# A change to a kernel

A Trainium2 kernel in Tile. Each change is traced through the code before it is run; then its result is given, and at the end why.

## The inputs

From the reference program:

~~~python
D_MODEL = 1024
BATCH = 1
SEQ = 256
DEPTH = 2
BLOCK = 128
HEAD_DIM = 64
N_HEADS_FOX = 16
N_HEADS_DIL = 16
WIDTH_FOX = N_HEADS_FOX * HEAD_DIM
WIDTH_DIL = N_HEADS_DIL * HEAD_DIM
DIL_PATTERNS = ((128, 1), (512, 4), (2048, 16))
N_HEADS_RET = 4
RET_QK_DIM = 256
RET_V_DIM = 512
RET_CHUNK = 128
ROT_BASE = 10000.0
EPS = 1e-6
NEG = -1e30
N_EVEN = (DEPTH + 1) // 2
N_ODD = DEPTH // 2
EVEN_IN = 4 * WIDTH_FOX + N_HEADS_FOX + 4 * WIDTH_DIL
EVEN_MIX = WIDTH_FOX + WIDTH_DIL
ODD_IN = 2 * N_HEADS_RET * RET_QK_DIM + 2 * N_HEADS_RET * RET_V_DIM
ODD_MIX = N_HEADS_RET * RET_V_DIM
f32 = jnp.float32
N_HEADS = 8
N_KV = 2
HPG = N_HEADS // N_KV
ATTN_W = N_HEADS * HEAD_DIM
KV_W = N_KV * HEAD_DIM
CONV_CH = D_MODEL - ATTN_W
CONV_W = 3
D_MIX = ATTN_W + CONV_CH
CMP_BLOCK = 32
CMP_STRIDE = 16
CMP_HIDDEN = 256
SEL_BLOCK = 64
SEL_TOPN = 16
WINDOW = 512
WIN_QBLOCK = 128
SEL_QCHUNK = 64
D_FF = 2816
N_EXPERTS = 8
TOP_K = 2
D_FF_EXPERT = 1408
N_DENSE = (DEPTH + 1) // 2
def setup_inputs(seed=0):
    out = dict(first_inputs(seed))
    for name, value in second_inputs(seed + 1).items():
        if name != "x":
            out[name + "_2"] = value
    return out
def setup_inputs(seed=0):
    import zlib
    import numpy as np
    out = dict(_drawn_inputs(seed))
    spreads = {}
    factors = {'even_norm': 4.29, 'cmp_pos_2': 4.638, 'cmp_b1_2': 8.0, 'cmp_b2_2': 8.0, 'odd_norm': 8.0}
    for name, (base, spread) in spreads.items():
        noise = np.random.default_rng([zlib.crc32(name.encode()), seed]).standard_normal(out[name].shape)
        drawn = base * np.exp(spread * noise) if base else spread * noise
        out[name] = jnp.asarray(drawn.astype(out[name].dtype))
    for name, factor in factors.items():
        out[name] = (out[name] * factor).astype(out[name].dtype)
    return out
~~~

## The kernel

This version passes the check below. Parts that the changes do not touch are left out, as marked.

~~~python
# ... lines 1 to 5 stand in the diff
from concourse import mybir
F32 = mybir.dt.float32
F32R = mybir.dt.float32r
BF = mybir.dt.bfloat16
I32 = mybir.dt.int32
AF = mybir.ActivationFunctionType
ALU = mybir.AluOpType
AX = mybir.AxisListType.X
S, D = 256, 1024
NEG = -1e30
# ... lines 16 to 27 stand in the diff
            t = self.raw_p.tile([128, 2048], F32, name="w_raw")
            self.nc.sync.dma_start(t[:, :ap.shape[1]], ap)
            self.raw[self.loaded] = (t, ap.shape[1])
            self.loaded += 1
    def split(self, upto):
        while self.split_to < min(upto, len(self.src)):
            self.load(self.split_to + 1)
            t, w = self.raw.pop(self.split_to)
            hi = self.hi_p.tile([128, 2048], F32R, name="w_hi")
            lo = self.lo_p.tile([128, 2048], F32R, name="w_lo")
            n = 2048 // self.pieces
# ... lines 39 to 52 stand in the diff
class Side:
    def __init__(self):
        self.queue, self.active = [], []
        self.every, self.count, self.ticks, self.delay = 1, 0, 0, 1
    def add(self, gen):
        self.queue.append([gen, self.ticks + self.delay])
    def run(self, it):
        it[1] += 1
        it[2] = next(it[0], "end")
# ... lines 62 to 67 left out
    def pump(self):
        self.count += 1
        if self.count % self.every == 0:
            self.advance()
    def advance(self):
# ... lines 73 to 76 left out
        if self.queue and self.ticks > self.queue[0][1] and (not self.active or self.active[-1][1] >= 3):
            self.active.append([self.queue.pop(0)[0], 0, None])
            self.run(self.active[-1])
    def drain(self):
        while self.queue or self.active:
            self.pre()
            self.advance()
class Stack:
    def __init__(self, nc, tc, ctx, a, out, order, dbg=None):
        self.nc, self.tc, self.a, self.out, self.dbg = nc, tc, a, out, dbg or {}
        self.const = ctx.enter_context(tc.tile_pool(name="const", bufs=1))
        self.wpools = [ctx.enter_context(tc.tile_pool(name=n, bufs=b))
# ... lines 89 to 95 stand in the diff
        self.pend = []
    def bank(self, shape):
        return self.ps.tile(shape, F32, name="ps")
    def small(self, w, name, dt=F32):
        return self.sm.tile([128, w], dt, name=name)
    def spare(self):
        return self.wpools[0].tile([128, 2048], F32, name="w_raw")[:].rearrange("p (t d) -> p t d", t=2)
    def rows(self, *aps, queue=None):
        t = self.spare()
        for i, ap in enumerate(aps):
            (queue or self.nc.gpsimd).dma_start(t[:, i, :], bass.AP(tensor=ap.tensor, offset=ap.offset,
                                                                  ap=[[0, 128], [1, D]]))
        return [t[:, i, :] for i in range(len(aps))]
    def mm3(self, out, l, r, start, stop):
        t = self.nc.tensor
        t.matmul(out, l[0], r[0], start=start, stop=False, skip_group_check=True)
        t.matmul(out, l[0], r[1], start=False, stop=False, skip_group_check=True)
        t.matmul(out, l[1], r[0], start=False, stop=stop, skip_group_check=True)
    def evac(self):
        self.side.pre()
        for f in self.pend:
            f()
        self.pend = []
    def feature_unit(self, done, chunks=2):
        self.evac()
        w = [t[:, :1024 * chunks].rearrange("p (k c) -> p k c", k=8) for t in self.W.next()]
        ps = self.bank([128, 2, S])
        for c in range(chunks):
            for k in range(8):
                self.mm3(ps[:, c, :], [t[:, k, c * 128:(c + 1) * 128] for t in w],
# ... lines 126 to 167 stand in the diff
        x, y, t = self.small(1, "rs_x"), self.small(1, "rs_y"), self.small(1, "rs_t")
        v.tensor_scalar(x[:], var, 0.5 * mul, 0.5 * eps, op0=ALU.mult, op1=ALU.add)
        yi = y[:].bitcast(I32)
        v.tensor_single_scalar(yi, x[:].bitcast(I32), 1, op=ALU.logical_shift_right)
        v.tensor_scalar(yi, yi, -1, 0x5f3759df - (1 << 22) - (1 << 31), op0=ALU.mult, op1=ALU.add)
        for _ in range(3):
            v.scalar_tensor_tensor(t[:], y[:], y[:], x[:], op0=ALU.mult, op1=ALU.mult)
            v.scalar_tensor_tensor(y[:], t[:], 1.5, y[:], op0=ALU.subtract, op1=ALU.mult)
# ... lines 176 to 178 left out
    def add_to_x(self, tt, acc, factor):
        for n, d in enumerate(self.halves()):
            xs = self.x[:, tt, d]
            if factor == 1.0:
                self.nc.vector.tensor_add(xs, xs, acc[n][:])
            else:
                self.nc.vector.scalar_tensor_tensor(xs, xs, factor, acc[n][:], op0=ALU.mult, op1=ALU.add)
    def rms(self, tt, g, out):
        xs = self.x[:, tt, :]
        ss = self.small(1, "ss")
        self.nc.scalar.activation(out, xs, AF.Square, accum_out=ss[:])
# ... lines 190 to 196 stand in the diff
        st = self.sm.tile([128, 2, 6], F32, name="ln_st")
        for n, d in enumerate(self.halves()):
            if acc is not None:
                v.scalar_tensor_tensor(xs[:, d], xs[:, d], ALPHA, acc[n][:], op0=ALU.mult, op1=ALU.add)
            if rms is not None:
                v.tensor_mul(xs[:, d], xs[:, d], rms[0][:, d])
            v.bn_stats(st[:, n, :], xs[:, d])
        mv = self.small(2, "ln_mv")
        v.bn_aggr(mv[:], st[:])
        if rms is None:
            r = self.rsqrt(mv[:, 1:2], 1.0, 1e-5)
        else:
            v.scalar_tensor_tensor(mv[:, 1:2], rms[1], 1e-5, mv[:, 1:2], op0=ALU.mult, op1=ALU.add)
# ... lines 210 to 230 stand in the diff
    def scores(self, q, kz, extra):
        S1, S0 = self.bank([128, 2, 256]), self.bank([128, 2, 128])
        for i, (a, b) in enumerate(((0, 0), (0, 1), (1, 0))):
            self.nc.tensor.matmul(S1[:], q[a][:, 128:256], kz[b][:], start=i == 0, stop=False, skip_group_check=True)
        extra(S1, S0, 1)
        for i, (a, b) in enumerate(((0, 0), (0, 1), (1, 0))):
            self.nc.tensor.matmul(S0[:], q[a][:, 0:128], kz[b][:, :, 0:128], start=i == 0, stop=False,
                                  skip_group_check=True)
# ... lines 239 to 244 left out
    def softmax(self, P, S1, S0, gate=None):
# ... lines 246 to 251 left out
        for p, src, o in ((P1, S1, 0), (P0, S0, 2)):
            for h in range(2):
                s.activation(p[:, h, :], src[:, h, :], AF.Exp, bias=mx[:, o + h:o + h + 1],
# ... lines 255 to 259 left out
        for h in range(2):
            v.tensor_scalar(P1[:, h, :], P1[:, h, :], rs[:, h:h + 1], None, op0=ALU.mult)
            s.activation(P0[:, h, :], P0[:, h, :], AF.Copy, scale=rs[:, 2 + h:3 + h])
        return P1, P0
    def transpose_p(self, P, P1, P0):
        T1, T0 = self.bank([128, 2, 2, 128]), self.bank([128, 2, 128])
# ... lines 266 to 280 left out
    def setup(self, dm):
        nc, a, c = self.nc, self.a, self.const
        self.x = c.tile([128, 2, D], F32, name="x")
        self.xs = self.spare()
        cst = c.tile([128, 328], F32, name="cst")
        g, = self.rows(a["even_norm"], queue=nc.scalar)
        for tt in range(2):
# ... lines 288 to 290 left out
        self.W.load(RAW - 2)
# ... lines 292 to 295 left out
        self.xT = [c.tile([128, 8, S], F32R, name=f"xT{i}") for i in range(2)]
        for tt in range(2):
            self.rms(tt, g, self.xs[:, tt, :])
        nc.vector.tensor_copy(self.identr[:], self.ident)
        nc.vector.tensor_copy(self.cm[:], cst[:, 128:256])
    def even(self):
        nc, a, tc = self.nc, self.a, self.tc
        with ExitStack() as ctx:
# ... lines 304 to 323 left out
            self.split_into(dm[0][:], dm[1][:], dmf[:])
            def fa_done(ps):
                z, ab, u, l = (self.xs[0:16, 0, S * i:S * i + S] for i in range(4))
                v = nc.vector
                v.tensor_scalar(z, ps[0:16, 0, :], bf[:], None, op0=ALU.add)
                v.scalar_tensor_tensor(ab, z, -1.0, z, op0=ALU.mult, op1=ALU.min)
                nc.scalar.activation(ab, ab, AF.Exp)
                v.tensor_scalar(u, ab, 1.0, None, op0=ALU.add)
                nc.scalar.activation(l, u, AF.Ln)
                v.tensor_scalar(u, u, -1.0, None, op0=ALU.add)
                v.tensor_sub(ab, ab, u)
                v.tensor_scalar(u, u, 1.0, None, op0=ALU.add)
# ... lines 336 to 338 left out
                v.scalar_tensor_tensor(l, z, 0.0, l, op0=ALU.min, op1=ALU.subtract)
                v.memset(u, 1.0)
                v.tensor_tensor_scan(z, u, l, 0.0, op0=ALU.mult, op1=ALU.subtract)
                self.split_into(cc[0][:], cc[1][:], z)
# ... lines 343 to 362 left out
            pairs, vs, gs = {}, {}, {}
            self.side.every = 2
            def qk_done(i, ps):
                q = [io.tile([128, S], F32R, name=f"q{j}") for j in range(2)]
                self.split_into(q[0][:], q[1][:], ps[:, 0, :], 0.125)
                kz = kzs[i % 2]
                for g in range(2):
                    r = slice(64 * g, 64 * g + 64)
                    self.split_into(kz[0][r, g, :], kz[1][r, g, :], ps[r, 1, :])
                pairs[i] = (q, kz)
            def v_done(i, ps):
                t = io.tile([128, 2, S], F32, name="v")
                nc.scalar.activation(t[:], ps[:], AF.Copy)
                vs[i] = t
            def g_done(i, ps):
                th = io.tile([128, 2, S], F32, name="th", bufs=1)
                nc.scalar.activation(th[:], ps[:], AF.Tanh, scale=0.5)
                t = io.tile([128, 2, S], F32, name="g")
                nc.vector.scalar_tensor_tensor(t[:], th[:], 1.0, ps[:], op0=ALU.add, op1=ALU.mult)
                gs[i] = t
            def attend(i, ch):
                q, kz = pairs.pop(i)
# ... lines 385 to 388 left out
                PT = self.transpose_p(P, P1, P0)
                yield
                o = self.o.tile([128, S], F32, name="o")
                vt = vs[ch // 2][:].rearrange("p t (c h d) -> p t c h d", c=2, h=2)[:, :, ch % 2]
                self.pv(o, PT, vt[:, 0], vt[:, 1], True, True)
                yt = P.tile([128, S], F32, name="y", bufs=1)
                nc.vector.scalar_tensor_tensor(yt[:], o[:], 0.5, gs[ch // 2][:, ch % 2, :], op0=ALU.mult, op1=ALU.mult)
                self.split_into(y[0][:, ch, :], y[1][:, ch, :], yt[:])
# ... lines 397 to 403 stand in the diff
                    for e in range(2):
# ... lines 405 to 417 stand in the diff
        nc, a, tc, v = self.nc, self.a, self.tc, self.nc.vector
        with ExitStack() as ctx:
            self.sm = ctx.enter_context(tc.tile_pool(name="sm", bufs=4))
            big = ctx.enter_context(tc.tile_pool(name="l1", bufs=1))
            y = [big.tile([128, 16, S], F32R, name=f"y{i}") for i in range(2)]
            cs = big.tile([128, 2, S], F32, name="cs")
            nc.gpsimd.dma_start(cs[:], a["cossin"])
            dec = big.tile([128, 4, S], F32, name="dec")
# ... lines 426 to 428 left out
            def rot_done(key, ps):
# ... lines 430 to 435 left out
                self.split_into(p[0][:], p[1][:], r[:])
                qk[key] = p
            def v_done(c, ps):
                if c == 0:
                    vs[0] = [io.tile([128, 2, 512], F32R, name=f"v{j}") for j in range(2)]
                d = slice(256 * c, 256 * c + 256)
                self.split_into(vs[0][0][:, :, d], vs[0][1][:, :, d], ps[:])
            def g_done(h, c, ps):
                if c == 0:
                    gs[h] = io.tile([128, 2, 512], F32, name="gs", bufs=2)
                th = io.tile([128, 2, S], F32, name="rt")
                nc.scalar.activation(th[:], ps[:], AF.Tanh, scale=0.5)
                v.scalar_tensor_tensor(gs[h][:, :, 256 * c:256 * c + 256], th[:], 1.0, ps[:], op0=ALU.add, op1=ALU.mult)
                if c == 1:
                    ready.add(h)
            def retain(h, q, k, vv):
                st = self.bank([128, 2, S])
                for sb in range(2):
                    for j in range(2):
                        l = [t[:, j, sb * 128:(sb + 1) * 128] for t in k]
                        self.mm3(st[:, sb, :], l, [t[:, j, :] for t in q], j == 0, j == 1)
# ... lines 457 to 462 left out
                self.split_into(Ap[0][:], Ap[1][:], A[:])
                yield
                o = [self.bank([128, 512]) for _ in range(2)]
                for tt, b, sb, first, last in ((0, 0, 0, True, True), (1, 1, 0, True, False), (1, 2, 1, False, True)):
                    self.mm3(o[tt][:], [t[:, b, :] for t in Ap], [t[:, sb, :] for t in vv], first, last)
                yield
                yn = io.tile([128, 2, 512], F32, name="yn")
                for tt in range(2):
# ... lines 471 to 474 left out
                    v.scalar_tensor_tensor(mr[:], mv[:, 0:1], -1.0, r[:], op0=ALU.mult, op1=ALU.mult)
                    nc.scalar.activation(yn[:, tt, :], o[tt][:], AF.Identity, bias=mr[:], scale=r[:])
                while h not in ready:
                    yield
                for tt in range(2):
                    v.scalar_tensor_tensor(yn[:, tt, :], yn[:, tt, :], 0.5, gs[h][:, tt, :], op0=ALU.mult, op1=ALU.mult)
                    ps = self.bank([128, 4, 128])
                    for c in range(4):
                        nc.tensor.transpose(ps[:, c, :], yn[:, tt, c * 128:(c + 1) * 128], self.ident)
                    d = slice(tt * 128, (tt + 1) * 128)
# ... lines 485 to 503 stand in the diff
                ms = self.small(1, "ms")
# ... lines 505 to 512 stand in the diff
        with ExitStack() as ctx:
            self.sm = ctx.enter_context(tc.tile_pool(name="sm", bufs=4))
            big = ctx.enter_context(tc.tile_pool(name="mx", bufs=1))
            cv = ctx.enter_context(tc.tile_pool(name="conv", bufs=1))
            P = ctx.enter_context(tc.tile_pool(name="mxp", bufs=2))
            two = lambda n, sh, dt=F32R, pool=None: [(pool or big).tile(sh, dt, name=f"{n}{j}") for j in range(2)]
            yc, q = two("yc", [128, 4, S]), two("q", [128, 4, S])
            osum = big.tile([128, 4, S], F32, name="osum")
# ... lines 521 to 531 left out
            def q_done(j, ps):
                self.split_into(q[0][:, 2 * j:2 * j + 2, :], q[1][:, 2 * j:2 * j + 2, :], ps[:], 0.125)
            def k_done(ps):
                for i, n in enumerate(("s", "w")):
                    for g in range(2):
                        r = slice(64 * g, 64 * g + 64)
                        self.split_into(kz[n][0][r, g, :], kz[n][1][r, g, :], ps[r, i, :])
            def v_done(ps):
                s.activation(vv[:], ps[:], AF.Copy)
            def gates_done(ps):
                th = cv.tile([32, S], F32, name="t")
                s.activation(th[:], ps[0:32, 0, :], AF.Tanh, scale=0.5)
                pt = self.bank([128, 2, 32])
                for tt in range(2):
                    nc.tensor.transpose(pt[:, tt, :], th[:, tt * 128:(tt + 1) * 128], self.ident[0:32, 0:32])
                v.tensor_scalar(gt[:], pt[:], 0.5, 0.5, op0=ALU.mult, op1=ALU.add)
# ... lines 548 to 571 left out
            def bg_done(j, ps):
                for i in range(2):
# ... lines 574 to 576 left out
                    v.tensor_scalar(t[:], z[:, 2:S + 2], wc[:, c, 2:3], None, op0=ALU.mult)
                    v.scalar_tensor_tensor(t[:], z[:, 1:S + 1], wc[:, c, 1:2], t[:], op0=ALU.mult, op1=ALU.add)
                    v.scalar_tensor_tensor(t[:], z[:, 0:S], wc[:, c, 0:1], t[:], op0=ALU.mult, op1=ALU.add)
                    v.tensor_mul(t[:], t[:], ps[:, i, :])
                    self.split_into(yc[0][:, c, :], yc[1][:, c, :], t[:])
            with tc.tile_pool(name="cmp", bufs=1) as cp:
                win = [two(f"win{c}", [128, 578], pool=cp) for c in range(2)]
                Z = two("Z", [128, 640], pool=cp)
# ... lines 585 to 600 left out
                def c_done(ps):
                    for c in range(2):
                        wb = cp.tile([128, 2, 16, 8], F32, name="wb")
                        wf = cp.tile([128, 16, 2, 15], F32, name="wf")
                        for g in range(2):
                            for par in range(2):
                                src = ps[64 * g:64 * g + 64, c, par::2].rearrange("p (m b) -> p m b", b=8)
                                dst = wb[64 * par:64 * par + 64, g]
                                if par:
                                    s.activation(dst, src, AF.Copy)
                                else:
                                    v.tensor_copy(dst, src)
# ... lines 613 to 617 left out
                        self.split_into(win[c][0][:, 0:480], win[c][1][:, 0:480],
                                        wf[:].rearrange("p j g n -> p (j g n)"))
                hid = [cp.tile([32, 2, 256], F32, name=f"hid{j}") for j in range(2)]
                def hidden(c):
                    hp = self.bank([128, 256])
                    for h in range(2):
                        self.evac()
                        w = [t[:].rearrange("p (k c) -> p k c", k=8) for t in self.W.next()]
                        for k in range(8):
                            j = 30 * (8 * h + k)
                            self.mm3(hp[:], [t[:, j:j + 128] for t in win[c]], [t[:, k, :] for t in w],
# ... lines 629 to 631 left out
                def gelu():
                    x, u = (h[:] for h in hid)
                    v.tensor_mul(u, x, x)
                    v.tensor_scalar(u, u, 0.044715, 1.0, op0=ALU.mult, op1=ALU.add)
                    v.tensor_mul(u, u, x)
                    s.activation(u, u, AF.Tanh, scale=0.7978845608028654)
                    v.scalar_tensor_tensor(u, u, 1.0, x, op0=ALU.add, op1=ALU.mult)
                    ps = self.bank([128, 2, 2, 32])
# ... lines 640 to 643 left out
                    s.activation(hT[:], ps[:], AF.Copy, scale=0.5)
                def compressed():
                    kp = self.bank([128, 15])
# ... lines 647 to 651 left out
                    v.tensor_scalar(kf[:], kp[:], b2k[:], None, op0=ALU.add)
                    for g in range(2):
                        r = slice(64 * g, 64 * g + 64)
                        hi, lo = (t[r, 64 * g:64 * g + 576].rearrange("p (a b) -> p a b", b=144)[:, :, 0:15] for t in Z)
                        src = kf[r, None, :].to_broadcast([64, 4, 15])
                        s.activation(hi, src, AF.Copy)
                        v.tensor_sub(lo, src, hi.bitcast(F32))
# ... lines 659 to 664 left out
                    vp = self.bank([128, 64])
# ... lines 666 to 673 left out
                def cmp_scores():
                    ps = self.bank([128, S])
                    for p in range(4):
                        self.mm3(ps[:], [t[:, 128 * p:128 * p + 128] for t in Z], [t[:, p, :] for t in q], p == 0, p == 3)
                    sc = cp.tile([128, S], F32, name="sc")
                    s.activation(sc[:], ps[:], AF.Copy)
                    pt = self.bank([128, 2, 8, 16])
# ... lines 681 to 691 left out
                    v.reduce_sum(sm[:], e[:], axis=AX)
                    v.reciprocal(sm[:], sm[:])
                    v.tensor_mul(sm[:], sm[:], gt[:, :, 0:8])
                    for tt in range(2):
                        v.tensor_mul(e[:, tt], e[:, tt], sm[:, tt, :, None].to_broadcast([128, 8, 16]))
                        v.tensor_mul(e[:, tt], e[:, tt], self.cmm[:, tt, None, :].to_broadcast([128, 8, 16]))
                    pb = self.bank([128, S])
                    for tt in range(2):
# ... lines 700 to 706 stand in the diff
                self.feature_unit(gates_done, 1)
                self.side.every = 2
                for p in range(4):
                    for kind in ("s", "w"):
                        self.side.add(attend(p, kind))
                self.feature_unit(c_done)
                for c in range(2):
                    hidden(c)
                gelu()
                for j in range(2):
                    for c in (2 * j, 2 * j + 1):
                        self.feature_unit(lambda ps, c=c: uc_done(c, ps))
# ... lines 719 to 725 stand in the diff
            self.side.drain()
            for p in range(4):
                o = self.o.tile([128, S], F32, name="o")
# ... lines 729 to 735 stand in the diff
        with ExitStack() as ctx:
            self.sm = ctx.enter_context(tc.tile_pool(name="sm", bufs=4))
            big = ctx.enter_context(tc.tile_pool(name="ff", bufs=1))
            io = ctx.enter_context(tc.tile_pool(name="ffio", bufs=2))
            h = [big.tile([128, 22, S], F32R, name=f"h{i}") for i in range(2)]
            def up_done(j, ps):
                th = io.tile([128, S], F32, name="th")
                nc.scalar.activation(th[:], ps[:, 0, :], AF.Tanh, scale=0.5)
                v.scalar_tensor_tensor(th[:], th[:], 1.0, ps[:, 0, :], op0=ALU.add, op1=ALU.mult)
                v.scalar_tensor_tensor(th[:], th[:], 0.5, ps[:, 1, :], op0=ALU.mult, op1=ALU.mult)
                self.split_into(h[0][:, j, :], h[1][:, j, :], th[:])
            def up_tokens(j, ps):
                th = io.tile([128, 2, 128], F32, name="th")
                pt = self.bank([128, S])
                nc.scalar.activation(th[:], ps[:, :, 0:128], AF.Tanh, scale=0.5)
                v.scalar_tensor_tensor(th[:], th[:], 1.0, ps[:, :, 0:128], op0=ALU.add, op1=ALU.mult)
                v.scalar_tensor_tensor(th[:], th[:], 0.5, ps[:, :, 128:256], op0=ALU.mult, op1=ALU.mult)
# ... lines 753 to 767 stand in the diff
        with ExitStack() as ctx:
            self.sm = ctx.enter_context(tc.tile_pool(name="sm", bufs=4))
            big = ctx.enter_context(tc.tile_pool(name="moe", bufs=1))
            io = ctx.enter_context(tc.tile_pool(name="moeio", bufs=2))
            big_ = lambda n, sh, dt=F32: big.tile([128] + sh, dt, name=n)
            iota, before, lower = big_("iota", [S]), big_("before", [2, 128], BF), big_("lower", [8, 8])
            nc.gpsimd.dma_start(iota[:], a["iota"])
            nc.gpsimd.dma_start(lower[:], a["lower"])
# ... lines 776 to 779 left out
            def route(ps):
# ... lines 781 to 783 left out
                pt = self.bank([128, 2, 32])
# ... lines 785 to 808 left out
                pp = self.bank([128, 3, 8])
# ... lines 810 to 815 left out
                v.scalar_tensor_tensor(slot[:], pp[:, 0:2, :], 1.0, sel[:], op0=ALU.add, op1=ALU.mult)
                v.tensor_scalar(slot[:], slot[:], -1.0, None, op0=ALU.add)
                v.reduce_max(mx[:, 0:1], pp[:, 2, :], axis=AX)
                v.tensor_copy(most[:], mx[:, 0:1])
            self.feature_unit(route, 1)
            self.evac()
            hp = [t[:].rearrange("p k s -> p (k s)").rearrange("p (t d) -> p t d", t=2) for t in self.xT]
            self.split_into(hp[0], hp[1], self.x[:])
            nc.gpsimd.tensor_scalar(self.x[:], self.x[:], ALPHA, None, op0=ALU.mult)
            xe = {}
            def gather(e, base):
# ... lines 827 to 832 left out
                xt = [[io.tile([128, 8, 128], F32R, name=f"xe{j}", bufs=3) for j in range(2)] for _ in range(2)]
                for k in range(0, 8, 2):
                    ps = self.bank([128, 2, 2, 128])
# ... lines 836 to 841 left out
                    for i in range(2):
                        self.split_into(xt[i][0][:, k:k + 2], xt[i][1][:, k:k + 2], ps[:, :, i])
                    yield
                DT, gs = io.tile([128, 2, 2, 128], F32R, name="DT"), self.small(2, "gs")
                pt, pg = self.bank([128, 2, 2, 128]), self.bank([128, 2])
# ... lines 847 to 856 left out
            def up(W, e):
                x, _, _ = xe[e]
                he = hes[e] = io.tile([128, 11, 128], F32, name="he")
                for j in range(0, 11, 2):
                    n = min(2, 11 - j)
                    ps = self.bank([128, 2, 2, 128])
                    for i in range(n):
                        w = [t[:].rearrange("p (k c) -> p k c", k=8) for t in W.next()]
                        for k in range(8):
                            self.mm3(ps[:, i], [t[:, k, :] for t in x], [t[:, k, :] for t in w], k == 0, k == 7)
                        self.side.pump()
                    th = io.tile([128, 2, 128], F32, name="th")
                    s.activation(th[:, :n], ps[:, :n, 0, :], AF.Tanh, scale=0.5)
                    v.scalar_tensor_tensor(th[:, :n], th[:, :n], 1.0, ps[:, :n, 0, :], op0=ALU.add, op1=ALU.mult)
                    v.scalar_tensor_tensor(he[:, j:j + n], th[:, :n], 0.5, ps[:, :n, 1, :], op0=ALU.mult, op1=ALU.mult)
                    yield
            def down(W, e):
                he = hes.pop(e)
                hT = [io.tile([128, 11, 128], F32R, name=f"hT{j}", bufs=1) for j in range(2)]
                for c in range(0, 11, 4):
                    n = min(4, 11 - c)
                    ps = self.bank([128, 4, 128])
                    for i in range(n):
                        nc.tensor.transpose(ps[:, i, :], he[:, c + i, :], self.ident)
                    self.split_into(hT[0][:, c:c + n], hT[1][:, c:c + n], ps[:, :n])
                acc = [self.bank([128, 512]) for _ in range(2)]
                for c in range(0, 11, 2):
                    n = min(2, 11 - c)
                    w = [t[:, :1024 * n].rearrange("p (k c) -> p k c", k=n) for t in W.next()]
                    for k in range(n):
                        for i in range(2):
                            self.mm3(acc[i][:], [t[:, c + k, :] for t in hT], [t[:, k, i * 512:(i + 1) * 512] for t in w],
                                     c + k == 0, c + k == 10)
                    self.side.pump()
                return acc
            def scatter(e, acc, direct=False):
                _, DT, gs = xe.pop(e)
                y = [io.tile([128, D], F32R, name=f"ye{j}", bufs=1) for j in range(2)]
                for i in range(2):
                    d = slice(512 * i, 512 * i + 512)
                    s.activation(y[0][:, d], acc[i][:], AF.Copy, scale=gs)
                    v.scalar_tensor_tensor(y[1][:, d], acc[i][:], gs, y[0][:, d].bitcast(F32), op0=ALU.mult,
                                           op1=ALU.subtract)
                yield
                for i in range(2):
                    d = slice(512 * i, 512 * i + 512)
                    for tt in range(2):
                        ps = self.bank([128, 512])
# ... lines 905 to 909 left out
                        else:
                            t = io.tile([128, 512], F32, name="part")
                            s.activation(t[:], ps[:], AF.Copy)
                            nc.gpsimd.tensor_add(self.x[:, tt, d], self.x[:, tt, d], t[:])
            def experts(W, base):
                for _ in gather(0, base):
                    pass
                run = up(W, 0)
                for e in range(8):
                    if e % 2 and e < 7:
                        self.side.add(gather(e + 1, base))
                    for _ in run:
                        pass
                    self.side.drain()
                    if e < 7:
                        run = up(W, e + 1)
                        next(run)
                    self.side.add(scatter(e, down(W, e), e == 7))
                self.side.drain()
            first = self.W.used
# ... lines 930 to 936 stand in the diff
                nc.sync.dma_start(self.out[tt * 128:(tt + 1) * 128, :], self.x[:, tt, :])
def run_all(nc, tc, a, out, order, dbg=None, upto=99):
    with ExitStack() as ctx:
        k = Stack(nc, tc, ctx, a, out, order, dbg)
        k.even()
        if upto >= 1:
            k.odd()
        if upto >= 3:
# ... lines 945 to 954 left out
def _rows(w, chunks):
    return np.concatenate([w[c * 128:(c + 1) * 128] for c in chunks], axis=1)
def _sl(a, n):
    return slice(a, a + n)
def even_weights(i):
# ... lines 960 to 962 left out
    for half in (1, 0):
        q = 4112 if half else 0
        k, v, g = (q + 1024, q + 2048, q + 3072)
        for j in range(4):
            us.append(_cols(w, _sl(v + 256 * j, 256)))
            if half and j == 0:
                us.append(_cols(w, _sl(4096, 16), zero))
            us.append(_cols(w, _sl(g + 256 * j, 256)))
            for e in (2 * j, 2 * j + 1):
                us.append(_cols(w, _sl(q + 128 * e, 128), _sl(k + 128 * e, 128)))
    us += [_rows(wo, (c, c + 1)) for c in list(range(8, 16, 2)) + list(range(0, 8, 2))]
    return us
def odd_weights(i):
    w, wo = i["odd_w_in"][0], i["odd_w_out"][0]
    us = []
    for h in range(4):
        v, g = 2048 + 512 * h, 4096 + 512 * h
        us += [_cols(w, _sl(v, 256)), _cols(w, _sl(v + 256, 256))]
        for q in (256 * h, 1024 + 256 * h):
            us.append(_cols(w, slice(q, q + 256, 2), slice(q + 1, q + 256, 2)))
        us += [_cols(w, _sl(g, 256)), _cols(w, _sl(g + 256, 256))]
    return us + [_rows(wo, (c, c + 1)) for c in range(0, 16, 2)]
def mixer_weights(i, l):
# ... lines 986 to 994 left out
    for j in range(2):
        us += [_cols(w, _sl(u + 128 * e, 128), _sl(c + 128 * e, 128)) for e in (2 * j, 2 * j + 1)]
        us.append(_cols(w, _sl(b + 256 * j, 256)))
# ... lines 998 to 1003 left out
def moe_weights(i):
    us = [_cols(np.concatenate([i["moe_router_2"][0], np.zeros((D, 120), np.float32)], axis=1), slice(None))]
    last = []
    for e in range(8):
# ... lines 1008 to 1010 left out
        us += up[:2] + last + up[2:]
        last = [_rows(d, (c, c + 1)) for c in range(0, 10, 2)] + [_rows(d, (10,))]
    return us + last
# ... lines 1014 to 1036 left out
def layout(i, upto=99):
# ... lines 1038 to 1049 left out
    for n in ("ln_in_g_2", "ln_in_b_2", "ln1_g_2", "ln1_b_2", "ln2_g_2", "ln2_b_2", "cmp_b1_2"):
# ... lines 1051 to 1063 left out
def kernel(**inputs):
    import concourse.bacc as bacc
    from concourse.bass_utils import run_bass_kernel_spmd
# ... lines 1067 to 1075 left out
~~~

## The check

Each version is built for the chip and then run in the instruction-level simulator with its race detector on. The run must end, and the outputs must be finite and agree with the reference within bounds. A version can fail by a data race, a semaphore race, a deadlock, NaN or inf, wrong values, a read of memory that it has not written, or a refusal by the build. The simulator fills memory that was never written with NaN and refuses most reads of bytes that still belong to an earlier tile. Tile gives a tile its slot at its first write; tiles of one tag take their slots in the order in which the code first writes them, while other ready work may be reordered; a deadlock over slots is found when the kernel is built.

## Change 1, to the kernel above

~~~diff
--- before.py
+++ after.py
@@ -1,5 +1,5 @@
 import math
-from contextlib import ExitStack
+from contextlib import ExitStack, nullcontext
 import numpy as np
 import concourse.bass as bass
 import concourse.tile as tile
@@ -16,12 +16,12 @@
 ALPHA = 4 ** 0.25
 RAW, HILO, AHEAD = 5, 4, 2
 class Weights:
-    def __init__(self, nc, pools, src):
-        self.nc, self.src = nc, src
+    def __init__(self, tc, pools, src):
+        self.tc, self.nc, self.src = tc, tc.nc, src
         self.raw_p, self.hi_p, self.lo_p = pools
         self.raw, self.parts = {}, {}
         self.loaded = self.split_to = self.used = 0
-        self.pieces = 2
+        self.pieces, self.after = 2, None
     def load(self, upto):
         while self.loaded < min(upto, len(self.src)):
             ap = self.src[self.loaded]
@@ -39,14 +39,17 @@
             for c in range(0, w, n):
                 d = slice(c, min(c + n, w))
                 self.nc.scalar.activation(hi[:, d], t[:, d], AF.Copy)
-                self.nc.vector.tensor_sub(lo[:, d], t[:, d], hi[:, d].bitcast(F32))
+                with self.tc.issue_after(self.after.ins) if self.after else nullcontext():
+                    self.nc.vector.tensor_sub(lo[:, d], t[:, d], hi[:, d].bitcast(F32))
             self.parts[self.split_to] = (hi, lo)
             self.split_to += 1
             self.load(self.split_to + RAW)
     def ahead(self):
         self.split(self.used + 1 + AHEAD)
-    def next(self):
-        self.ahead()
+    def next(self, ahead=True):
+        if ahead:
+            self.ahead()
+        self.split(self.used + 1)
         p = self.parts.pop(self.used)
         self.used += 1
         return p
@@ -89,7 +92,7 @@
                        for n, b in (("w_raw", RAW), ("w_hi", HILO), ("w_lo", HILO))]
         full, half = iter(range(a["wts"].shape[0])), iter(range(a["wth"].shape[0]))
         self.src = [a["wts"][next(full)] if w == 2048 else a["wth"][next(half)] for w in order]
-        self.W = Weights(nc, self.wpools, self.src)
+        self.W = Weights(tc, self.wpools, self.src)
         self.ps = ctx.enter_context(tc.tile_pool(name="ps", bufs=7, space=bass.MemoryType.PSUM))
         self.o = ctx.enter_context(tc.tile_pool(name="po", bufs=1, space=bass.MemoryType.PSUM))
         self.side = Side()
@@ -126,42 +129,52 @@
                          [t[:, k, :] for t in self.xT], k == 0, k == 7)
             self.side.pump()
         self.pend.append(lambda: done(ps))
-    def token_unit(self, done):
+    def token_units(self, *dones):
         self.evac()
-        w = [t[:].rearrange("p (k c) -> p k c", k=8) for t in self.W.next()]
-        ps = self.bank([128, 2, S])
+        ps, ws = [], []
         for tt in range(2):
-            for k in range(8):
-                self.mm3(ps[:, tt, :], [t[:, k, tt * 128:(tt + 1) * 128] for t in self.xT],
-                         [t[:, k, :] for t in w], k == 0, k == 7)
-            self.side.pump()
-        self.pend.append(lambda: done(ps))
-    def out_units(self, chunks, parts, acc=None, done=None):
+            for i in range(len(dones)):
+                if tt == 0:
+                    ws.append([t[:].rearrange("p (k c) -> p k c", k=8) for t in self.W.next()])
+                    ps.append(self.bank([128, 2, S]))
+                for k in range(8):
+                    self.mm3(ps[i][:, tt, :], [t[:, k, tt * 128:(tt + 1) * 128] for t in self.xT],
+                             [t[:, k, :] for t in ws[i]], k == 0, k == 7)
+                self.side.pump()
+        for done, p in zip(dones, ps):
+            self.pend.append(lambda done=done, p=p: done(p))
+    def out_units(self, chunks, parts, acc=None, done=None, last=4):
         first = acc is None
         if first:
             acc = [[self.bank([128, 512]) for _ in range(2)] for _ in range(2)]
         pairs = [chunks[i:i + 2] for i in range(0, len(chunks), 2)]
-        weights = lambda: [t[:].rearrange("p (k c) -> p k c", k=2) for t in self.W.next()]
-        for i, pair in enumerate(pairs[:-2] if done else pairs):
+        view = lambda ts: [t[:].rearrange("p (k c) -> p k c", k=2) for t in ts]
+        def mm(tt, n, w, k, c, stop):
+            self.mm3(acc[tt][n][:], [t[:, tt * 128:(tt + 1) * 128] for t in parts(c)],
+                     [t[:, k, n * 512:(n + 1) * 512] for t in w], first and c == chunks[0], stop)
+        for pair in pairs[:-last] if done else pairs:
             self.evac()
-            w = weights()
+            w = view(self.W.next())
             for tt in range(2):
                 for k, c in enumerate(pair):
-                    l = [t[:, tt * 128:(tt + 1) * 128] for t in parts(c)]
                     for n in range(2):
-                        self.mm3(acc[tt][n][:], l, [t[:, k, n * 512:(n + 1) * 512] for t in w],
-                                 first and i == 0 and k == 0, False)
+                        mm(tt, n, w, k, c, False)
                 self.side.pump()
         if done:
             self.evac()
-            ws = [weights(), weights()]
+            ws = [view(self.W.next(False)) for _ in pairs[-last:]]
+            units = list(zip(ws, pairs[-last:]))
             for tt in range(2):
+                for w, pair in units[:-1]:
+                    for k, c in enumerate(pair):
+                        for n in range(2):
+                            mm(tt, n, w, k, c, False)
+                w, pair = units[-1]
                 for n in range(2):
-                    for w, pair in zip(ws, pairs[-2:]):
-                        for k, c in enumerate(pair):
-                            self.mm3(acc[tt][n][:], [t[:, tt * 128:(tt + 1) * 128] for t in parts(c)],
-                                     [t[:, k, n * 512:(n + 1) * 512] for t in w], False, c == pairs[-1][-1])
-                done(tt, acc[tt])
+                    for k, c in enumerate(pair):
+                        mm(tt, n, w, k, c, c == chunks[-1])
+                self.W.after = done(tt, acc[tt])
+                self.W.split(self.W.used + (2 if tt == 0 else 3))
         return acc
     def rsqrt(self, var, mul, eps):
         v = self.nc.vector
@@ -190,7 +203,8 @@
         r = self.rsqrt(ss[:], 1.0 / D, 1e-6)
         for n, d in enumerate(self.halves()):
             self.nc.vector.scalar_tensor_tensor(out[:, d], xs[:, d], r[:], g[:, d], op0=ALU.mult, op1=ALU.mult)
-            self.transpose_half(tt, n, out[:, d])
+            ins = self.transpose_half(tt, n, out[:, d])
+        return ins
     def layer_norm(self, tt, g, b, acc=None, transpose=True, rms=None):
         v = self.nc.vector
         xs = self.x[:, tt, :]
@@ -210,21 +224,21 @@
             r = self.rsqrt(mv[:, 1:2], 1.0, 0.0)
         for n, d in enumerate(self.halves()):
             v.scalar_tensor_tensor(xs[:, d], xs[:, d], mv[:, 0:1], g[:, d], op0=ALU.subtract, op1=ALU.mult)
-            v.scalar_tensor_tensor(xs[:, d], xs[:, d], r[:], b[:, d], op0=ALU.mult, op1=ALU.add)
+            ins = v.scalar_tensor_tensor(xs[:, d], xs[:, d], r[:], b[:, d], op0=ALU.mult, op1=ALU.add)
             if transpose:
-                self.transpose_half(tt, n, xs[:, d])
+                ins = self.transpose_half(tt, n, xs[:, d])
+        return ins
     def split_into(self, hi, lo, src, scale=1.0):
         self.nc.scalar.activation(hi, src, AF.Copy, scale=scale)
         if scale == 1.0:
-            self.nc.vector.tensor_sub(lo, src, hi.bitcast(F32))
-        else:
-            self.nc.vector.scalar_tensor_tensor(lo, src, scale, hi.bitcast(F32), op0=ALU.mult, op1=ALU.subtract)
+            return self.nc.vector.tensor_sub(lo, src, hi.bitcast(F32))
+        return self.nc.vector.scalar_tensor_tensor(lo, src, scale, hi.bitcast(F32), op0=ALU.mult, op1=ALU.subtract)
     def transpose_half(self, tt, n, src):
         ps = self.bank([128, 4, 128])
         for k in range(4):
             self.nc.tensor.transpose(ps[:, k, :], src[:, k * 128:(k + 1) * 128], self.ident)
         d = slice(tt * 128, (tt + 1) * 128)
-        self.split_into(self.xT[0][:, 4 * n:4 * n + 4, d], self.xT[1][:, 4 * n:4 * n + 4, d], ps[:])
+        return self.split_into(self.xT[0][:, 4 * n:4 * n + 4, d], self.xT[1][:, 4 * n:4 * n + 4, d], ps[:])
     def dump(self, name):
         if name in self.dbg:
             self.nc.gpsimd.dma_start(self.dbg[name].rearrange("(t p) d -> p t d", p=128), self.x[:])
@@ -397,7 +411,7 @@
             for half in (1, 0):
                 for j in range(4):
                     b = half * 4 + j
-                    self.token_unit(lambda ps, b=b: v_done(b, ps))
+                    self.token_units(lambda ps, b=b: v_done(b, ps))
                     if b == 4:
                         self.feature_unit(fa_done, 1)
                     self.feature_unit(lambda ps, b=b: g_done(b, ps))
@@ -405,13 +419,13 @@
                         ch = 2 * b + e
                         self.feature_unit(lambda ps, ch=ch: (qk_done(ch, ps), self.side.add(attend(ch, ch))))
             g, = self.rows(a["odd_norm"])
+            self.xs = self.spare()
             part = lambda c: [t[:, c, :] for t in y]
             acc = self.out_units(list(range(8, 16)), part)
             self.side.drain()
-            self.xs = self.spare()
             def done(tt, acc):
                 self.add_to_x(tt, acc, 1.0)
-                self.rms(tt, g, self.xs[:, tt, :])
+                return self.rms(tt, g, self.xs[:, tt, :])
             self.out_units(list(range(0, 8)), part, acc, done)
         self.dump("d0")
     def odd(self):
@@ -485,19 +499,18 @@
                     self.split_into(y[0][:, 4 * h:4 * h + 4, d], y[1][:, 4 * h:4 * h + 4, d], ps[:])
                     yield
             for h in range(4):
-                for c in range(2):
-                    self.token_unit(lambda ps, c=c: v_done(c, ps))
+                self.token_units(*(lambda ps, c=c: v_done(c, ps) for c in range(2)))
                 for key in ("q", "k"):
                     self.feature_unit(lambda ps, key=key: rot_done(key, ps))
                 self.evac()
                 self.side.add(retain(h, qk["q"], qk["k"], vs[0]))
                 for c in range(2):
-                    self.token_unit(lambda ps, h=h, c=c: g_done(h, c, ps))
+                    self.token_units(lambda ps, h=h, c=c: g_done(h, c, ps))
             self.evac()
             gf, = self.rows(a["final_norm"])
             gi, bi = self.rows(a["ln_in_g_2"], a["ln_in_b_2"])
             part = lambda c: [t[:, c, :] for t in y]
-            acc = self.out_units(list(range(0, 12)), part)
+            acc = self.out_units(list(range(0, 8)), part)
             self.side.drain()
             def done(tt, acc):
                 self.add_to_x(tt, acc, 1.0)
@@ -505,8 +518,8 @@
                 sq = io.tile([128, D], F32, name="yn")
                 nc.scalar.activation(sq[:], self.x[:, tt, :], AF.Square, accum_out=ms[:])
                 v.tensor_scalar(ms[:], ms[:], 1.0 / D, 1e-6, op0=ALU.mult, op1=ALU.add)
-                self.layer_norm(tt, gi, bi, rms=(gf, ms[:]))
-            self.out_units(list(range(12, 16)), part, acc, done)
+                return self.layer_norm(tt, gi, bi, rms=(gf, ms[:]))
+            self.out_units(list(range(8, 16)), part, acc, done)
         self.dump("d2")
     def mixer(self, l):
         nc, a, tc, v, s = self.nc, self.a, self.tc, self.nc.vector, self.nc.scalar
@@ -700,7 +713,7 @@
                         nc.tensor.transpose(pb[:, tt * 128:(tt + 1) * 128], e[:, tt].rearrange("p h n -> p (h n)"),
                                             self.ident)
                     s.activation(PcT[:], pb[:], AF.Copy)
-                self.token_unit(v_done)
+                self.token_units(v_done)
                 for j in range(2):
                     self.feature_unit(lambda ps, j=j: q_done(j, ps))
                 self.feature_unit(k_done)
@@ -719,7 +732,8 @@
                         if j == 0:
                             (compressed, cmp_scores)[c]()
                     self.feature_unit(lambda ps, j=j: bg_done(j, ps))
-            g, b = self.rows(a["ln1_g_2"][l], a["ln1_b_2"][l])
+                    if j == 0:
+                        g, b = self.rows(a["ln1_g_2"][l], a["ln1_b_2"][l])
             self.evac()
             part = lambda c: [t[:, c % 4, :] for t in (q if c < 4 else yc)]
             acc = self.out_units([4, 5, 6, 7], part)
@@ -729,7 +743,7 @@
                 nc.tensor.matmul(o[:], vblk[:, p].rearrange("p g d -> p (g d)"), PcT[:], start=True, stop=True)
                 v.tensor_add(osum[:, p, :], osum[:, p, :], o[:])
                 self.split_into(q[0][:, p, :], q[1][:, p, :], osum[:, p, :])
-            self.out_units([0, 1, 2, 3], part, acc, lambda tt, acc: self.layer_norm(tt, g, b, acc))
+            self.out_units([0, 1, 2, 3], part, acc, lambda tt, acc: self.layer_norm(tt, g, b, acc), 2)
         self.dump(f"d{3 + 2 * l}")
     def ffn(self):
         nc, a, tc, v = self.nc, self.a, self.tc, self.nc.vector
@@ -753,15 +767,12 @@
                 for tt in range(2):
                     nc.tensor.transpose(pt[:, tt * 128:(tt + 1) * 128], th[:, tt, :], self.ident)
                 self.split_into(h[0][:, j, :], h[1][:, j, :], pt[:])
-            for j in range(22):
-                if j < 2:
-                    self.token_unit(lambda ps, j=j: up_tokens(j, ps))
-                else:
-                    self.feature_unit(lambda ps, j=j: up_done(j, ps))
+            self.token_units(*(lambda ps, j=j: up_tokens(j, ps) for j in range(2)))
+            for j in range(2, 22):
+                self.feature_unit(lambda ps, j=j: up_done(j, ps))
             g, b = self.rows(a["ln2_g_2"][0], a["ln2_b_2"][0])
             part = lambda c: [t[:, c, :] for t in h]
-            acc = self.out_units(list(range(18)), part)
-            self.out_units(list(range(18, 22)), part, acc, lambda tt, acc: self.layer_norm(tt, g, b, acc))
+            self.out_units(list(range(22)), part, done=lambda tt, acc: self.layer_norm(tt, g, b, acc))
         self.dump("d4")
     def moe(self):
         nc, a, tc, v, s = self.nc, self.a, self.tc, self.nc.vector, self.nc.scalar
@@ -930,7 +941,7 @@
             experts(self.W, 0)
             rv = nc.values_load(most[0:1, 0:1])
             with tc.If(rv > 128):
-                experts(Weights(nc, self.wpools, self.src[first:]), 128)
+                experts(Weights(tc, self.wpools, self.src[first:]), 128)
             g, b = self.rows(a["ln2_g_2"][1], a["ln2_b_2"][1], queue=nc.sync)
             for tt in range(2):
                 self.layer_norm(tt, g, b, transpose=False)
~~~

### Trace

1. Hunks, in order.
- Import of `nullcontext`.
- `Weights` takes `tc` and gains `after`.
- The `tensor_sub` into `lo` is placed under `issue_after(self.after.ins)`.
- `next(ahead=True)` always calls `split(self.used + 1)`.
- `token_units` interleaves one or two units, with one PSUM bank and one hi/lo pair for each.
- `out_units` holds `last` units (default 4) of tags `w_hi`/`w_lo`, calls `done` after each token half, sets `W.after`, then splits 2 or 3 more units.
- `rms`, `layer_norm`, `split_into` and `transpose_half` return their last vector instruction.
- In `even`, `self.xs = self.spare()` (tag `w_raw`) moves ahead of the first `out_units`.
- `odd` uses paired token units and the cut 8/8.
- `mixer` issues `rows` earlier and passes `last=2`.
- `ffn` makes one `out_units` call over 22 chunks.
- The MoE builds its second `Weights` with `tc`.

2. `token_units` with two dones. At tt=0, i=0 it takes W.next() and a bank; at i=1 it takes another of each. Two hi/lo pairs are held plus at most two split ahead: the second `next` runs `split(used+3)`, so the pairs are u, u+1, u+2 and u+3, against four slots. The `ps` tag has 7 banks and two are held. The lambdas bind `done=done, p=p`; the generator's lambdas bind `c=c` or `j=j`. In `odd`, `v_done` with c=0 makes `vs[0]` before c=1 uses it, as the order of `pend` shows. Closed.

3. Start flags in `mm`: `first and c == chunks[0]`. For chunk 0, k=0, each (tt, n) bank gets start once, on the first of the three products, since `mm3` passes start only there. In `ffn` there are 11 pairs: `pairs[:-4]` gives 7 and the last 4 follow. Stop comes at `c == chunks[-1]` = 21, the last k. When `acc` is passed in, `first` is False and nothing clears. Numbers are right.

4. Return values. `rms` returns the `tensor_sub` of its last `transpose_half`, a VectorE instruction. `layer_norm` with transpose does the same. The `done` of `even` and that of `odd` both return it, and the lambdas return it by expression. So `W.after` is never None after a done. Its `.ins` is a vector instruction, and the guarded `tensor_sub` is on the same engine, so the edge is real.

5. hi/lo slots with last=4. Let u be `used` at the start of the done part. Each ordinary `next` ends with `split_to = used + 2` after its increment, so split_to = u+2 and, through `self.load(self.split_to + RAW)`, loaded = u+7. The four `next(False)` calls run `split(u+1)`, `split(u+2)`, both empty; then `split(u+3)` splits unit u+2 and loads to u+8; `split(u+4)` splits unit u+3 and loads to u+9 (last index u+8). An extra call of `ahead` in unseen lines before this would reach only split_to = u+3 and give the same end. All four hi and lo slots are now held by ws.

6. After done(0): `self.W.split(self.W.used + 2)`, with used = u+4, splits units u+4 and u+5. Their hi tiles need the slots of ws[0] and ws[1], freed by the tt=1 matmuls, which stand later in the code. Does that block by itself? Those matmuls need ws, `parts(c)` and acc[1], none written by the new splits, and they are on another engine. Tile may issue them while the split waits. No cycle through `w_hi` alone.

7. The same moment for tag `w_raw`, 5 slots, in `even`. The tiles by first write in the code: g (`rows(a["odd_norm"])`, a DMA at once), then later raw loads. Raw tiles u+4, u+5, u+6, u+7, u+8 are loaded and not yet split when done(0) is traced. g is live until `rms` of tt=1.
 - g + u+4 + u+5 + u+6 + u+7 = 5 slots.
 - The load of u+8 must wait until one of these is free; the first is u+4, freed once its split has read it.
 - Where does xs stand? `self.spare()` moved up, but a slot comes at the first write. Printed writers of `self.xs` are `setup`, `fa_done` (earlier units, older tile) and `rms`, whose `activation(out, xs, AF.Square, ...)` is in done(0). Four lines of `attend` are left out; its printed lines do not use it. So xs is first written after the load of u+8.

8. xs therefore comes after u+8 in the tag's order, and needs a second freed slot: units u+4 and u+5 must both be split. Before the change their `tensor_sub` had no tie to done, so they could run ahead of the norm once the hi slots were free. Now each is traced under `issue_after(self.after.ins)`, where `after` is what done(0) returned.

9. Following the chain:
 - The lo `tensor_sub` of u+4 reads raw tile u+4 and has an edge to the last `tensor_sub` of rms(0).
 - That one reads PSUM filled by transposes of `out[:, d]`, which is xs.
 - xs's first write, the Square activation, needs a `w_raw` slot after u+8's load.
 - u+8's load needs a slot, and xs another. The holders are g (read by rms(1), whose own xs write is in the same tile) and raws u+4..u+7. Each raw is freed only after its lo `tensor_sub`.
 - Those of u+4 and u+5 wait on rms(0); u+6 and u+7 are split later still and carry `after` too.
 This closes a loop. Could g free a slot? rms(1) writes the same xs tile, which has no slot, and its reads of g follow that write. No. Could hardware timing free one? The edge is in program structure, so no schedule escapes.

10. Clamping: could `min(upto, len(self.src))` stop the loads? `odd_weights` and later units follow the even ones, so u+8 exists.

11. Remaining places. In `odd`, two `rows` calls hold two raw slots, written before `out_units`; `done` uses `io` tile `yn` and `self.x` in place, so no new raw tile is first written in done. `ffn` holds one raw slot for g and b and does its norm in place. `mixer` does likewise, with `rows` at j == 0 still before the layer norm. The second `Weights` starts with `after = None`, so no edge crosses the `If` from it. None of these has the loop.

12. Weighing: the slot loop over `w_raw` at the end of `even` is met at build on every schedule. Nothing earlier in the kernel fails. The forecast is a deadlock found by the build, with residual doubt only for an unseen write to the new xs in the left-out lines of `attend`.

Verdict before the run: it deadlocks (chance of passing: 12 in 100).

### Result

The version deadlocked.

~~~text
DeadlockException: Deadlock detected!
Tile w_raw_3185 (needed by I-3186, InstDMACopy from kernel.py::29) is waiting for a slot of tag 'w_raw' (without tag= or offset=, a tile's tag is its name) of pool 'w_raw' (bufs=5); all of that tag's slots are held by w_raw_2928, w_raw_3011, w_raw_3084, w_raw_3136, w_raw_3177.
If the tiles on a line above must be live at the same time, raise bufs= for their tag or give some of them another tag.
  line 1083, in kernel: with tile.TileContext(nc) as tc:
~~~

## Trying a fix

Steps 7 to 9 found this loop: w_raw_3185 is the load of u+8; w_raw_3177, 3136, 3084 and 3011 are u+7 to u+4, and w_raw_2928 is g. Moving `self.spare()` claimed no slot, so xs needs a first write before those loads.

~~~diff
--- before.py
+++ after.py
@@ -421,4 +421,5 @@
             g, = self.rows(a["odd_norm"])
             self.xs = self.spare()
+            nc.gpsimd.memset(self.xs[:, 0, 0:1], 0.0)
             part = lambda c: [t[:, c, :] for t in y]
             acc = self.out_units(list(range(8, 16)), part)
~~~

The memset gives xs its slot right after g. At done(0) the five slots hold g, xs and u+4 to u+6; the loads of u+7 and u+8 wait, but rms(0) needs neither, so the splits of u+4 and u+5 can follow it. Only three slots then serve weights, which ws[0] to ws[3] can pass through. The Square overwrites the zeros. The remaining risk is a later fault that the build never reached, or a hidden use of xs in attend. Chance of passing: 85 in 100.

The patched version passed the check.

The pass confirms that an early write to xs removes the loop; the patched version was not run on a chip. It cures the fault: the memset reserves the slot and keeps `issue_after` and the four held units. It gives up one `w_raw` slot of weight prefetch from before the first `out_units` until rms(1). The forecast's hidden use of xs in `attend` concerned left-out lines. No other printed `done` first writes a `w_raw` tile.

## Why change 1 failed

The deciding rules are that a tile takes its slot at its first write and that tiles of one tag are first written in code order; both come from the check's statement. Before the change the `tensor_sub` into `lo` had no edge to the norm, so the weight splits could free raw slots ahead of `done(0)`, and xs could still wait its turn behind the loads.

On a chip. The build stops while the instructions are being ordered, so no program exists and nothing reaches a chip.

The trace in hindsight. The forecast was right, and steps 7 to 9 decided it. Step 1 is wrong in one detail that the cause does not rest on: it says that 2 or 3 more units are split after each `done`. `self.W.split(self.W.used + (2 if tt == 0 else 3))` gives a bound on `split_to`, so two units are split after done(0) and only one more after done(1). The recount agrees: `split_to` is u+2 with loads up to index u+6 at the start, and the third and fourth `next(False)` add u+7 and u+8. The verdict leaned on one open point, an unseen write to xs in the left-out lines of `attend`; the deadlock, and the pass of the patched version with a single early write added, indicate that no such write gave it a slot in time.

To carry over. When a change ties slot-freeing reads, such as the weight splits, behind another instruction with `issue_after`, check that every tile that instruction depends on can get its slot without those reads: either its first write stands ahead of the loads of the same tag that would fill the slots, or enough slots of the tag come free in another way. Moving only the tile() call earlier does not reserve one.
